# A change to a kernel

A Trainium2 kernel in raw Bass. Each change is traced through the code before it is run; then its result is given, and at the end why.

## The inputs

From the reference program:

~~~python
D_MODEL = 1024
BATCH = 1
SEQ = 512
DEPTH = 2
N_A_LAYERS = DEPTH // 2
N_B_LAYERS = DEPTH - N_A_LAYERS
CHUNK = 128
GMLP_WIDTH = 2 * D_MODEL
GMLP_GROUPS = 16
GMLP_GROUP_DIM = GMLP_WIDTH // GMLP_GROUPS
N_HEADS = 16
HEAD_DIM = D_MODEL // N_HEADS
Q_BLOCK = 128
FFN_HIDDEN = -(-8 * D_MODEL // (3 * 256)) * 256
EPS = 1e-6
DEPTH_2 = 1
D_PLE = 256
M_HEADS = 4
M_QK = 128
M_V = 256
M_WIDTH = M_HEADS * M_V
M_CHUNK = 64
CONV_W = 4
A_HEADS = 8
A_DH = 64
A_WIDTH = A_HEADS * A_DH
IDX_HEADS = 8
IDX_DH = 64
TOPK_MAX = 256
REL_BUCKETS = 32
REL_MAX_DIST = 128
D_MIX = M_WIDTH + A_WIDTH
PROJ_SIZES = [
    M_HEADS * M_QK,
    M_HEADS * M_QK,
    M_WIDTH,
    M_WIDTH,
    M_WIDTH,
    2 * M_HEADS,
    A_WIDTH,
    A_WIDTH,
    A_WIDTH,
    A_WIDTH,
    IDX_HEADS * IDX_DH,
    IDX_DH,
    IDX_HEADS,
]
PROJ_TOTAL = int(sum(PROJ_SIZES))
SPLIT_POINTS = [int(v) for v in np.cumsum(PROJ_SIZES)[:-1]]
_drawn_inputs = setup_inputs
def setup_inputs(seed=0):
    out = dict(first_inputs(seed))
    for name, value in second_inputs(seed + 1).items():
        if name != "x":
            out[name + "_2"] = value
    return out
def setup_inputs(seed=0):
    import zlib
    import numpy as np
    out = dict(_drawn_inputs(seed))
    spreads = {}
    factors = {'pre_mix_g': 2.991,
     'post_ffn_g': 2.735,
     'a_b_in': 8.0,
     'a_ln_g': 8.0,
     'a_ln_b': 48.082,
     'kv_ada_b': 7.92,
     'kv_norm_g': 3.852,
     'k_norm_g': 8.0,
     'b_q_norm_g': 6.575,
     'rel_bias_2': 3.218,
     'm_norm_2': 3.551}
    for name, (base, spread) in spreads.items():
        noise = np.random.default_rng([zlib.crc32(name.encode()), seed]).standard_normal(out[name].shape)
        drawn = base * np.exp(spread * noise) if base else spread * noise
        out[name] = __import__('jax').numpy.asarray(drawn.astype(out[name].dtype))
    for name, factor in factors.items():
        out[name] = (out[name] * factor).astype(out[name].dtype)
    return out
~~~

## The kernel

This version passes the check below. Parts that the changes do not touch are left out, as marked.

~~~python
from contextlib import ExitStack
import numpy as np
import concourse.bass as bass
from concourse import mybir
from concourse.alu_op_type import AluOpType as ALU
F32 = mybir.dt.float32
F32R = mybir.dt.float32r
ACT = mybir.ActivationFunctionType
ds = bass.ds
P = 128
T = 512
NB = T // P
D = 1024
DC = D // P
GW = 2 * D
# ... lines 16 to 18 left out
NH, DH = 16, 64
MH, MQK, MV = 4, 128, 256
AH = 8
IH = 8
# ... lines 23 to 28 left out
KU = 4
# ... lines 30 to 35 left out
ADA_WIDE = 1024
WARM = 10
# ... lines 38 to 46 stand in the diff
def distance_buckets():
    dist = np.maximum(T - 1 - np.arange(UROW), 0)
# ... lines 49 to 85 left out
def build_program(nc, io):
    S = number_stages()
    ctx = ExitStack()
    with ctx:
        def sem(name):
            return ctx.enter_context(nc.semaphore(name))
        base = 16512
        cursor = [base]
        def place(name, shape, dt=F32, at=None):
            size = int(np.prod(shape[1:])) * 4
            if at is None:
                at = cursor[0]
# ... lines 98 to 105 stand in the diff
        w_hi = place("w_hi", [P, RING, KU, COLS], F32R)
        x_tok = place("x_tok", [P, NB, D])
        h_at = cursor[0]
        hh = place("hh", [P, DC, T], F32R)
        hl = place("hl", [P, DC, T], F32R)
        ident = place("ident", [P, P])
# ... lines 112 to 117 left out
        par_b = place("par_b", [P, 112])
        par_c = place("par_c", [P, 80])
        mod = place("mod", [P, 112])
        gain_at = cursor[0]
# ... lines 122 to 129 stand in the diff
        small = place("small", [P, 8])
        warm = place("warm", [P, 1])
# ... lines 132 to 137 left out
        sq = place("sq", [P, 2, T])
# ... lines 139 to 141 left out
        inv_diag = place("inv_diag", [P, NB, P])
        gate_row = place("gate_row", [P, T])
        tmp = place("tmp", [P, 4, T])
        iw = place("iw", [P, NB, IH])
        mt = place("mt", [P, 2, NB, MH])
        kvbf = place("kvbf", [16, 1])
        bgate = place("bgate", [MH, 2])
        rel = place("rel", [REL_BUCKETS, AH])
        best = place("best", [P, 8])
        spacer = place("spacer", [P, 8])
# ... lines 152 to 162 stand in the diff
        y_lo = place("y_lo", [P, NB, GW], F32R, at=ph + 32 * K)
        ada_first = place("ada_first", [P, 2, KU, ADA_HALF], at=ph)
        ada_next = place("ada_next", [P, 1 + len(ADA_DVE), KU, ADA_HALF], at=ph + 32 * K)
        ada_setup = place("ada_setup", [P, 3, ADA_HALF], at=ph + 82 * K)
        x_first = place("x_first", [P, DC, T], at=ph + 16 * K)
        ws_raw = place("ws_raw", [P, 16, P], at=ph)
        row_b = place("row_b", [P, 16, P], at=ph + 16 * K)
# ... lines 170 to 188 left out
            "gate": gate,
# ... lines 190 to 197 stand in the diff
        x_kept = place("x_kept", [P, DC, T], at=ph + 48 * K)
# ... lines 199 to 203 left out
        ixk = place("ixk", [P, T], at=ph + 42 * K)
# ... lines 205 to 207 left out
        az = place("az", [P, 4, T], at=ph + 74 * K)
# ... lines 209 to 215 stand in the diff
        xpad = place("xpad", [P, 2, 516], at=ph + 87 * K + 4608)
# ... lines 217 to 236 left out
        ms = ctx.enter_context(nc.psum_tensor("ms", [P, T], F32))
        ada_ps = ctx.enter_context(nc.psum_tensor("ada_ps", [P, T], F32))
        aux = ctx.enter_context(nc.psum_tensor("aux", [P, 2, T], F32))
# ... lines 240 to 252 left out
        par_in, x_landed, ws_in, b_in_in, q_bias_in, gates_in = (sem(n) for n in (
            "par_in", "x_landed", "ws_in", "b_in_in", "q_bias_in", "gates_in"))
        wf_in, fox_nd_out, xw_in, one_hot_in, rel_u_out, p_landed = (sem(n) for n in (
            "wf_in", "fox_nd_out", "xw_in", "one_hot_in", "rel_u_out", "p_landed"))
        stored, consts, par_t, par_ok, c_ok, xt_ps = (sem(n) for n in (
            "stored", "consts", "par_t", "par_ok", "c_ok", "xt_ps"))
        x_ready, ada_used, ada_ready, ada_sum, ada_half, sq_ready = (sem(n) for n in (
            "x_ready", "ada_used", "ada_ready", "ada_sum", "ada_half", "sq_ready"))
        sum_ready, std_ready, t_ready, h_hi, h_ready = (sem(n) for n in (
            "sum_ready", "std_ready", "t_ready", "h_hi", "h_ready"))
        sg_ready, a_hi, act_ready, ws_masked, wst_ps, wst_ready = (sem(n) for n in (
# ... lines 264 to 271 stand in the diff
            "kq_ready", "sw_zero", "sw_split_hi", "sw_split", "f_ps", "f_read"))
        ls_abs, ls_log, fox_d_ready = (sem(n) for n in (
            "ls_abs", "ls_log", "fox_d_ready"))
        xw_ps, xw_read, iw_ps, ix_ps, ix_relu, ix_added = (sem(n) for n in (
            "xw_ps", "xw_read", "iw_ps", "ix_ps", "ix_relu", "ix_added"))
        xpad_zero, xpad_ready, conv_ready, conv_used, u_ps = (sem(n) for n in (
            "xpad_zero", "xpad_ready", "conv_ready", "conv_used", "u_ps"))
        y_ps = sem("y_ps")
        row_u_ready, dmask_ready, mz_ready, ogate_ready, fg_ready, em_ready = (sem(n) for n in (
            "row_u_ready", "dmask_ready", "mz_ready", "ogate_ready", "fg_ready", "em_ready"))
        mt_ps, mt_ready, mk_scaled, gb_ps, gb_ready, qk_ps = (sem(n) for n in (
# ... lines 283 to 291 left out
        for kind, a in (("fox", fx), ("dsa", dx)):
# ... lines 293 to 309 left out
        def times(eng, n, body, unroll=False, first=0):
# ... lines 311 to 328 left out
        def half_columns(w):
            def src(i, j, k0, nk, dst):
                return [(dst, w[k0 * P:(k0 + nk) * P, T * j:T * (j + 1)].rearrange("(k p) n -> p k n", p=P))]
            return src
        def columns(w, c0, step):
            def src(i, j, k0, nk, dst):
# ... lines 335 to 338 left out
        def gu_src(w):
            wv = w.rearrange("(k p) (a f) -> p k a f", p=P, a=2)
            def src(i, j, k0, nk, dst):
# ... lines 342 to 394 left out
        def load_stage(sp, name, ada=None, unroll=False, skip=0):
            st = S[name]
            def group(i, j):
                load_group(sp, name, i, j)
                if ada:
                    ada(i, j)
            def body(i):
                group(i, 0)
                group(i, 1)
            if skip % 2:
                group(skip // 2, 1)
            first = (skip + 1) // 2
            if unroll or st.iters - first <= 1 or st.per_body % RING:
                for i in range(first, st.iters):
                    body(i)
            else:
                with sp.Fori(first, st.iters) as i:
                    body(i)
# ... lines 413 to 419 left out
        XB_BANKS = [(bank(0), aux[:, 0, :]), (bank(1), aux[:, 1, :]), (aux[:, 0, :], aux[:, 1, :]), (ms[:], ada_ps[:])]
        XT_BANKS = [ms[:], aux[:, 0, :], aux[:, 1, :], bank(2), bank(3)]
# ... lines 422 to 465 left out
        def fox_masks(pool, a, i):
            pool.wait_ge(a["rb_in"][i % 2], 2 * 16 * NB * (i // 2 + 1))
            for e in range(2):
                for b in range(NB):
                    diag = buffer_of(a["mb"], i)[e][:, OFF[b] + b * P:OFF[b] + (b + 1) * P]
                    last = pool.tensor_tensor(diag, diag, tri[:], ALU.add)
# ... lines 472 to 479 left out
        def dsa_masks(pool, a, i):
            for e in range(2):
# ... lines 482 to 490 left out
                for b in range(NB):
                    lo = (NB - 1 - b) * P
                    last = pool.tensor_tensor(buffer_of(a["mb"], i)[e][:, OFF[b]:OFF[b] + WIDTH[b]], a["rb"][:, e, lo:lo + WIDTH[b]],
# ... lines 494 to 662 left out
        def lead(eng, name, split, epilogue, following, unroll=False, started=False):
# ... lines 664 to 716 left out
        def _(sp):
# ... lines 718 to 739 left out
            sp.dma_start(b_in[:], io["a_b_in"][0:1, GW:2 * GW].broadcast_to([P, GW])).then_inc(b_in_in, 16)
            sp.wait_ge(par_t, 3)
            sp.wait_ge(ada_first_ps, 1)
            sp.dma_start(ws_raw[:], io["a_w_s"][0].rearrange("g t s -> t g s")).then_inc(ws_in, 16)
# ... lines 744 to 746 left out
            def par(dst, src, s):
                sp.dma_start(dst, src).then_inc(s, 16)
            par(kvbf[:], io["kv_b_f"].rearrange("(h a) -> h a", a=1), gates_in)
            for a in range(2):
# ... lines 751 to 783 stand in the diff
            load_out("mlp_out", {(0, 4): 16, (0, 6): 17, (1, 0): 18, (1, 2): 19})
# ... lines 785 to 787 left out
            load_stage(sp, "gu0", gu0_ada, unroll=True)
# ... lines 789 to 795 stand in the diff
            gain_load(2)
            load_stage(sp, "q")
            load_group(sp, "gate", 0, 0)
            sp.wait_ge(fox_d_ready, 1)
            sp.dma_start(io["fox_nd"], gl_f[:, 4, :]).then_inc(fox_nd_out, 16)
# ... lines 801 to 808 left out
            load_stage(sp, "fox_out", skip=1)
            load_stage(sp, "gu1")
# ... lines 811 to 817 stand in the diff
            load_stage(sp, "mv")
            sp.wait_ge(row_u_ready, 1)
            def store_rows(h):
                sp.dma_start(io["rel_u"][h:h + 1, 0:REL_COPIES, :], row_u[h:h + 1, :].unsqueeze(1).broadcast_to([1, REL_COPIES, UROW])) \
# ... lines 822 to 846 left out
        def _(act):
# ... lines 848 to 893 left out
            def feature_block(name, b, col, shift, keep):
                c = CH[name] + 2 * b + 1
                src = XB_BANKS[b][1]
# ... lines 897 to 1005 left out
            def head_norm_epilogue(dst, c0):
                def epi(st, i, j):
# ... lines 1008 to 1015 left out
                    act.activation(dst[:, t:t + 2, :], sums(j), ACT.Copy).then_inc(acc_read["act"], 1)
# ... lines 1017 to 1019 left out
            def head_deviation(c):
                for m in range(2):
                    act.wait_ge(hs_ps, c + m + 1)
                    if c >= 2:
                        act.wait_ge(kq_ready, c + m - 1)
# ... lines 1025 to 1031 stand in the diff
                    c = COLS * (2 * i + j)
                    act.activation(dst[:, :, c:c + COLS], sums_tok(j), ACT.Copy).then_inc(acc_read["act"], 1)
# ... lines 1034 to 1076 left out
            def scaled_epilogue(dst, scale):
                def epi(st, i, j):
                    wait_sums(act, st, i, j)
                    t = 4 * i + 2 * j
                    act.activation(dst[:, t:t + 2, :], sums(j), ACT.Copy, scale=scale).then_inc(acc_read["act"], 1)
                return epi
# ... lines 1083 to 1089 stand in the diff
            def conv_epilogue(st, i, j):
                for n in range(IX_STEP * (2 * i + j), IX_STEP * (2 * i + j + 1)):
                    w = WIDTH[1 + n // IH]
# ... lines 1093 to 1125 left out
            run_max = inv_diag[0:MH].rearrange("p b t -> p (b t)")
# ... lines 1127 to 1221 left out
        def _(pool):
            pool.memset(eps[:], EPS)
            pool.memset(ones[:], 1.0)
            pool.memset(ident[:], 0.0)
# ... lines 1226 to 1232 stand in the diff
            pool.drain()
            pool.affine_select(out=ident[:], in_=ident[:], compare_op=ALU.not_equal, fill=1.0, base=0,
                               pattern=[[-1, P]], channel_multiplier=1)
            pool.affine_select(out=tri[:], in_=tri[:], compare_op=ALU.is_ge, fill=NEG, base=0,
# ... lines 1237 to 1244 stand in the diff
                    c = CH[name] + k
                    pool.wait_ge(h_hi, c + 1)
                    pool.tensor_tensor(lo[:, k, :], tmp[:, c % 4, :], hi[:, k, :].bitcast(F32), ALU.subtract).then_inc(h_ready, 1)
            def lo_tokens(k):
                c = CH["y"] + k
                pool.wait_ge(h_hi, c + 1)
                pool.tensor_tensor(y_lo[:, :, k * P:(k + 1) * P], tmp[:, c % 4, :].rearrange("p (b n) -> p b n", b=NB),
                                   y_hi[:, k, :].bitcast(F32).rearrange("p (b n) -> p b n", b=NB), ALU.subtract).then_inc(h_ready, 1)
# ... lines 1253 to 1272 left out
            def mask_weights(st, i, j):
                if (i, j) == (0, 0):
                    pool.wait_ge(ws_in, 16)
                    pool.affine_select(out=ws_raw[:], in_=ws_raw[:], compare_op=ALU.is_ge, fill=0.0, base=0,
                                       pattern=[[0, 16], [-1, P]], channel_multiplier=1).then_inc(ws_masked, 1)
# ... lines 1278 to 1289 left out
            def gu_epilogue(st, i, j):
                f = 2 * i + j
                pool.wait_ge(a_hi, (FC if st.name == "gu1" else 0) + f + 1)
                pool.tensor_tensor(act_lo[:, ds(f, 1), :], tmp[:, 2 + j:3 + j, :], act_hi[:, ds(f, 1), :].bitcast(F32),
                                   ALU.subtract).then_inc(act_ready, 1)
            lead(pool, "gu0", split_lo, gu_epilogue, "down0", started=True)
            output_stage(1, "down0", "k", "hkv", 2)
            pool.memset(wf_raw[:], 0.0).then_inc(sw_zero, 1)
            def low_squares(c0):
                def epi(st, i, j):
                    for m in range(2):
                        pool.wait_ge(hsq_ready, c0 + 4 * i + 2 * j + m + 1)
                        pool.tensor_tensor(sq_lo[:, m, :], sq[:, m, :], sq_hi[:, m, :].bitcast(F32), ALU.subtract).then_inc(hsq_split, 1)
# ... lines 1303 to 1309 stand in the diff
            def first_masks(st, i, j):
# ... lines 1311 to 1364 left out
        def _(pe):
            pe.nop().then_inc(w_used, RING)
            def products(out, pairs, first, last, check=False):
                for n, (w, x) in enumerate(pairs):
                    ins = pe.matmul(out, w, x, start=first and n == 0, stop=last and n == len(pairs) - 1, skip_group_check=check)
                return ins
            def gemm(name, hi, lo, ready, ready0, after=None, unroll=False, second=None, before_chunk=None, n=None, iters=None):
                st = S[name]
                before = STAGES[STAGES.index(st) - 1] if st.group0 else None
                def body(i):
                    for j in range(2):
# ... lines 1376 to 1380 left out
                        for x, (k0, nk) in enumerate(st.units[j]):
                            s = slot_of(st, i, j, x)
                            pe.wait_ge(w_split, unit_no(st, i, j, x) + 1)
                            for kk in range(nk):
# ... lines 1385 to 1388 left out
                                if st.token_major:
                                    for b in range(NB):
                                        blk = slice(b * P, (b + 1) * P)
                                        wh, wl = w_hi[:, s, kk, :], w_lo[:, s, kk, :]
                                        ins = products(sums_tok(j)[:, b, :], ((a_hi[:, k, blk], wh), (a_hi[:, k, blk], wl), (a_lo[:, k, blk], wh)),
                                                       k == 0 and b % 2 == 0, k == kc - 1, True)
                                else:
                                    for m in range(2):
                                        col = slice(m * P, (m + 1) * P)
                                        wh, wl = w_hi[:, s, kk, col], w_lo[:, s, kk, col]
# ... lines 1399 to 1415 left out
            def first_pair(st, before, hi, lo, ready, ready0, after, before_chunk, n):
                for half in range(2):
                    tokens = slice(2 * P * half, 2 * P * (half + 1))
                    for j in range(2):
# ... lines 1420 to 1424 left out
                        for x, (k0, nk) in enumerate(st.units[j]):
# ... lines 1426 to 1428 left out
                            for kk in range(nk):
# ... lines 1430 to 1432 left out
                                for m in range(2):
                                    col = slice(m * P, (m + 1) * P)
                                    wh, wl = w_hi[:, s, kk, col], w_lo[:, s, kk, col]
# ... lines 1436 to 1444 left out
            def out_unit(name, hi, lo, ready, ready0):
                st = S[name]
                def fill(kk):
# ... lines 1448 to 1451 left out
                    wh, wl = wide_slot(w_hi, s)[:, kk, :], wide_slot(w_lo, s)[:, kk, :]
# ... lines 1453 to 1457 left out
            def gemm_out(n, name, hi, lo, ready, ready0, before_chunk=None, free=(), apart=False, begun=0):
# ... lines 1459 to 1461 left out
                def multiply(g, x, kk, b):
                    s, k = slot_of(st, 0, g, x), units[x][0] + kk
                    wh, wl = wide_slot(w_hi, s)[:, kk, :], wide_slot(w_lo, s)[:, kk, :]
# ... lines 1465 to 1642 left out
            def head_squares(c):
                for t in (c, c + 1):
# ... lines 1645 to 1647 left out
                    products(aux[:, t % 2, :], ((head_ones_r[:], sq_hi[:, t % 2, :]), (head_ones_r[:], sq_lo[:, t % 2, :])), True, True).then_inc(hs_ps, 1)
# ... lines 1649 to 1653 left out
            gemm("k", hh, hl, h_ready, CH["hkv"], squares_behind(0), unroll=True, n=1)
            def forget_gates(i, j):
                if (i, j) == (0, 0):
                    head_squares(6)
                if (i, j) == (1, 0):
# ... lines 1659 to 1666 stand in the diff
            gemm("q", hh, hl, h_ready, CH["h2"], squares_behind(8), unroll=True)
            def last_queries(i, j):
# ... lines 1669 to 1674 left out
            def to_features(out, src, k, done_sem):
# ... lines 1676 to 1682 left out
            attention_pe(pe, fx, out_unit("fox_out", og_hi_of, og_lo_of, h_ready, CH["og"]))
            gemm_out(2, "fox_out", og_hi_of, og_lo_of, h_ready, CH["og"], begun=1)
# ... lines 1685 to 1703 stand in the diff
                if k % 2 == 0 or k == 1:
                    return
                n0 = IX_STEP * (2 * i + j) + k - 3
                for n in (n0, n0 + 1):
                    b, h = 1 + n // IH, n % IH
# ... lines 1709 to 1716 left out
            def relative_rows(i, j, k):
                if (i, j, k) == (0, 0, 4):
                    pe.wait_ge(one_hot_in, 16)
                    pe.wait_ge(gates_in, 64)
                    pe.wait_ge(ix_relu, 3 * IH)
                    pe.matmul(aux[0:AH, 0, :], rel[:], one_hot[:, 0:T], start=True, stop=True)
                    pe.matmul(aux[0:AH, 1, 0:UROW - T], rel[:], one_hot[:, T:UROW], start=True, stop=True).then_inc(u_ps, 1)
            gemm("mv", hh, hl, h_ready, CH["h4"], unroll=True, before_chunk=relative_rows)
            gemm("aqk", hh, hl, h_ready, CH["h4"], unroll=True)
            gemm("av", hh, hl, h_ready, CH["h4"], unroll=True)
# ... lines 1727 to 1743 stand in the diff
            gemm("mz", hh, hl, h_ready, CH["h4"], unroll=True, before_chunk=gate_columns)
            pe.nop().then_inc(qk_ps, 1)
            pe.nop().then_inc(num_ps, 1)
            gemm("az", hh, hl, h_ready, CH["h4"], unroll=True)
# ... lines 1748 to 1811 left out
            def last_block(b):
                st = S["ple"]
                for x, (k0, nk) in enumerate(st.units[0]):
                    s = slot_of(st, st.iters - 1, 0, x)
                    pe.wait_ge(w_split, unit_no(st, st.iters - 1, 0, x) + 1)
                    for kk in range(nk):
                        k = k0 + kk
                        wh, wl = w_hi[:, s, kk, :], w_lo[:, s, kk, :]
# ... lines 1820 to 1822 left out
            def last_seconds(blocks):
# ... lines 1824 to 1830 left out
                for b in blocks:
                    for k in range(st.kchunks[1]):
                        wh, wl = w_hi[:, s, k, :], w_lo[:, s, k, :]
# ... lines 1834 to 1844 left out
        def _(dve):
# ... lines 1846 to 1898 left out
            def normed(name, col, shift=None, keep=False, kept=None, kept_sem=None, low=False):
                for k in range(DC):
                    c = CH[name] + k
                    free_tmp(c)
                    if kept is not None:
                        src = kept[:, k, :]
                        if kept_sem is not None:
                            dve.wait_ge(kept_sem, k + 1)
                    else:
                        src = XT_BANKS[k % len(XT_BANKS)]
                        dve.wait_ge(xt_ps, XT[name] + k + 1)
                    if keep:
                        dve.tensor_copy(x_kept[:, k, :], src)
                    dve.tensor_scalar(tmp[:, c % 4, :], src, col[:, k:k + 1], shift[:, k:k + 1] if shift is not None else None,
                                      ALU.mult, ALU.add if shift is not None else ALU.bypass).then_inc(t_ready, 1)
                    if low and k:
# ... lines 1915 to 1922 stand in the diff
                    ins = dve.tensor_tensor(square_sum[:, 4, :], square_sum[:, 0 if g == 1 else 4, :], square_sum[:, g, :], ALU.add)
                    if g == 3:
                        ins.then_inc(sum_ready, 1)
# ... lines 1926 to 1932 stand in the diff
                dve.tensor_scalar(square_sum[:, 2, :], square_sum[:, 0, :], 1.0 / D, EPS, ALU.mult, ALU.add).then_inc(sum_ready, 1)
            def output_tail(n, name, following, dst, col, shift=None, keep=False):
# ... lines 1935 to 1961 left out
                def features(b, k0=0, k1=4):
                    c = CH[name] + 2 * b
                    src = XB_BANKS[b][0]
# ... lines 1965 to 1999 left out
                features(2)
                features(3)
                low_part(2)
                low_part(3)
            dve.wait_ge(c_ok, 1)
            ada_unit(0)
            ada_unit(1)
            for n, (dst, r) in enumerate(((par_a, 112), (par_b, 104), (par_c, 74))):
# ... lines 2008 to 2010 left out
            dve.tensor_tensor(inv_diag[:], ident[:].unsqueeze(1).broadcast_to([P, NB, P]),
                              small[:, 4:8].unsqueeze(2).broadcast_to([P, NB, P]), ALU.mult).then_inc(diag_ready, 1)
# ... lines 2013 to 2019 left out
            normed("h0", scol[:], mod[:, 0:8], kept=x_first, kept_sem=kept_ready, low=True)
# ... lines 2021 to 2024 left out
            def weights_copies(q):
                dve.wait_ge(wst_ps, q + 1)
# ... lines 2027 to 2033 stand in the diff
                                             q_bias[:, g, :], ALU.mult, ALU.add)
            def v_epilogue(st, i, j):
# ... lines 2036 to 2040 left out
                dve.tensor_tensor(v[:, :, c:c + COLS], sums_tok(j), b_in[:, c:c + COLS].unsqueeze(1).broadcast_to([P, NB, COLS]),
                                  ALU.add).then_inc(acc_read["dve"], 1)
# ... lines 2043 to 2045 left out
                    dve.bn_stats(stats[:, b, 2 * i + j, :], v[:, b, c:c + COLS])
# ... lines 2047 to 2060 stand in the diff
                ins = dve.bn_aggr(moments[:, b, :], stats[:, b, :, :].rearrange("p a s -> p (a s)"))
            ins.then_inc(ln_moments, 1)
# ... lines 2063 to 2067 left out
            for g in range(0, GC, V_PART):
                for b in range(NB // 2):
                    part = v[:, b, g * P:(g + V_PART) * P]
                    dve.tensor_scalar(part, part, moments[:, b, 0:1], small[:, 4 + b:5 + b], ALU.subtract, ALU.mult).then_inc(v_norm, 1)
# ... lines 2072 to 2103 left out
                dve.tensor_copy(act_hi[:, ds(f, 1), :], tmp[:, 2 + j:3 + j, :]).then_inc(a_hi, 1)
            def gu0_epilogue(st, i, j):
# ... lines 2106 to 2119 stand in the diff
                    dve.wait_ge(hstd, c + 1)
                    dve.reciprocal(tmp[:, c % 2, :], tmp[:, c % 2, :])
                    dve.drain()
                    dve.scalar_tensor_tensor(dst[:, k, :], dst[:, k, :], gain, tmp[:, c % 2, :], ALU.mult, ALU.mult).then_inc(kq_ready, 1)
            dve.tensor_scalar(qgain[:], par_c[:, 33:34], DH ** -0.5, None, ALU.mult)
            head_norm(k_fox, par_c[:, 32:33], 0)
            def log_forget(f, ab, low, total, n):
# ... lines 2127 to 2130 left out
                dve.tensor_tensor(low, low, ab, ALU.subtract)
                dve.drain()
                rows_n = low.shape[0]
                dve.tensor_tensor_scan(total, ones[0:rows_n, 0:1].broadcast_to([rows_n, T]), low, 0.0, ALU.mult, ALU.add)
# ... lines 2135 to 2141 stand in the diff
            modulation(par_b[:, 8:16], mod[:, 72:80])
            normed("h2", scol[:], mod[:, 64:72], kept=x_kept)
# ... lines 2144 to 2146 left out
            modulation(par_b[:, 40:48], mod[:, 96:104])
            output_tail(2, "h3", "gu1", xs_fox, scol[:], mod[:, 88:96])
            def gu1_body(i):
# ... lines 2150 to 2169 stand in the diff
                part = score[:, OFF[b] - P:OFF[b] - P + WIDTH[b]]
                dve.wait_ge(ix_relu, n + 1)
                if h == 0:
                    dve.tensor_scalar(part, IX_HOMES[n % 4][:, 0:WIDTH[b]], iw[:, b, h:h + 1], None, ALU.mult).then_inc(ix_added, 1)
                else:
                    dve.drain()
                    dve.scalar_tensor_tensor(part, IX_HOMES[n % 4][:, 0:WIDTH[b]], iw[:, b, h:h + 1], part, ALU.mult, ALU.add).then_inc(ix_added, 1)
# ... lines 2177 to 2219 left out
            run_max = inv_diag[0:MH].rearrange("p b t -> p (b t)")
# ... lines 2221 to 2223 left out
            log_forget(sq[0:MH, 1, :], run_max, gate_row[0:MH, :], sq[0:MH, 1, :], 2)
            dve.tensor_tensor(sq[0:MH, 0, :], sq[0:MH, 0, :], sq[0:MH, 1, :], ALU.subtract)
            dve.drain()
# ... lines 2227 to 2233 stand in the diff
            def head_decays(h):
                dve.wait_ge(gb_ps, h + 1)
                dve.wait_ge(m_e_ready, h + 1)
                dve.tensor_copy(tmp[:, 0, :], ms[:])
                dve.drain()
                dve.tensor_tensor(tmp[:, 1, :].rearrange("p (b t) -> p b t", b=NB), tmp[:, 0, :].rearrange("p (b t) -> p b t", b=NB),
                                  tri_t[:].unsqueeze(1).broadcast_to([P, NB, P]), ALU.add).then_inc(gb_ready, 1)
# ... lines 2241 to 2337 left out
def kernel(**inputs):
# ... lines 2339 to 2344 left out
    for name, a in arrays.items():
        io[name.removesuffix("_2") if name in ("w_ple_2", "w_ple_gate_2") else name] = \
            nc.dram_tensor(f"in_{name}", a.shape, F32, kind="ExternalInput").ap()
# ... lines 2348 to 2353 left out
~~~

## The check

Each version is built for the chip and then run in the instruction-level simulator with its race detector on. The run must end, and the outputs must be finite and agree with the reference within bounds. A version can fail by a data race, a semaphore race, a deadlock, NaN or inf, wrong values, a read of memory that it has not written, or a refusal by the build. The simulator fills memory that was never written with NaN and refuses most reads of bytes that still belong to an earlier tile.

## Change 1, to the kernel above

~~~diff
--- before.py
+++ after.py
@@ -38,9 +38,11 @@
 ADA_WIDES = 12
 ADA_SLOTS = 48
 IX_STEP = 6
+IW_ROWS = MH + IH
 V_PART = 4
 TAIL = 4
 UROW = 640
+LO_ROW = 32
 REL_COPIES = 32
 O_MQ, O_MV, O_MO, O_MZ = 0, 1024, 2048, 3072
 O_IF, O_AQ, O_AV, O_AZ, O_IXQ, O_IXK, O_IXW = 4096, 4104, 5128, 5640, 6152, 6664, 6728
@@ -98,8 +100,7 @@
                 cursor[0] += (size + 31) // 32 * 32
             return nc.alloc_sbuf_tensor_at(name, shape, dt, offset=at)
         K = 1024
-        gain_d = nc.dram_tensor("gain_d", (4, D), F32, kind="Internal").ap()
-        row_d = nc.dram_tensor("row_d", (1, GW), F32, kind="Internal").ap()
+        turn_d = nc.dram_tensor("turn_d", (5, 32, P), F32, kind="Internal").ap()
         ring_at = cursor[0]
         raw = place("raw", [P, RING, KU, COLS])
         w_lo = place("w_lo", [P, RING, KU, COLS], F32R, at=ring_at)
@@ -122,8 +123,8 @@
         gain_row = place("gain_row", [P, D])
         square_sum = place("square_sum", [P, 5, NB])
         scol = place("scol", [P, 8])
-        bcol = place("bcol", [P, 8])
-        row_sum = place("row_sum", [P, 16])
+        turn_in = place("turn_in", [P, 32])
+        turn_out = place("turn_out", [P, 32])
         c_act = place("c_act", [P, 8])
         eps = place("eps", [P, 1])
         qgain = place("qgain", [P, 1])
@@ -152,11 +153,13 @@
         negmax = place("negmax", [P, 2, NB])
         rowsum = place("rowsum", [P, 2, NB])
         rowinv = place("rowinv", [P, 2, NB])
-        sel = place("sel", [MH, MH, P])
+        sel = place("sel", [P, MH, P], F32R)
         ph = cursor[0]
         room = 229344 - ph
-        assert room >= 98 * K, room
+        assert room >= 99 * K, room
         ada_raw = place("ada_raw", [P, 2, ADA_WIDE], at=ph + 88 * K)
+        sel_raw = place("sel_raw", [P, MH, P], at=ph + 96 * K)
+        gate_parts = place("gate_parts", [P, T], F32R, at=ph + 97 * K)
         u = place("u", [P, GC, T], at=ph)
         y_hi = place("y_hi", [P, GC, T], F32R, at=ph)
         v = place("v", [P, NB, GW], at=ph + 32 * K)
@@ -190,8 +193,7 @@
         }
         gl_f = place("gl_f", [16, 5, T], at=ph + 84 * K)
         wf_raw = place("wf_raw", [P, DC, P], at=ph + 68 * K)
-        wf_lo = place("wf_lo", [P, DC, P], F32R, at=ph + 68 * K)
-        wf_hi = place("wf_hi", [P, DC, P], F32R, at=ph + 72 * K)
+        wf = place("wf", [P, DC, P], F32R, at=ph + 72 * K)
         og_hi = place("og_hi", [P, DC, T], F32R, at=ph)
         og_lo = place("og_lo", [P, DC, T], F32R, at=ph + 16 * K)
         xs_fox = place("xs_fox", [P, NB, D], at=ph + 48 * K)
@@ -209,7 +211,7 @@
         dmask = place("dmask", [P, 1280], at=ph + 82 * K)
         score = place("score", [P, 1152], at=ph + 87 * K)
         p_in = place("p_in", [P, NB, DPLE], at=ph + 82 * K)
-        XW, X_IF, X_FG, X_IW = 2 * P, P, P + 32, P + 64
+        XW, X_IF, X_IW, X_FG = P, 64, 64 + MH, 96
         xw_raw = place("xw_raw", [P, DC, XW], at=ph)
         xw_lo = place("xw_lo", [P, DC, XW], F32R, at=ph)
         xw_hi = place("xw_hi", [P, DC, XW], F32R, at=ph + 87 * K)
@@ -264,8 +266,7 @@
             "sg_ready", "a_hi", "act_ready", "ws_masked", "wst_ps", "wst_ready"))
         v_added, v_gelu, ln_moments, ln_std, v_norm = (sem(n) for n in (
             "v_added", "v_gelu", "ln_moments", "ln_std", "v_norm"))
-        row_ready, row_moved, gain_col, gain_moved = (sem(n) for n in (
-            "row_ready", "row_moved", "gain_col", "gain_moved"))
+        turned, turn_stored, spread = (sem(n) for n in ("turned", "turn_stored", "spread"))
         mix_ps, mix_read, hsq_ready, hs_ps, hstd = (sem(n) for n in (
             "mix_ps", "mix_read", "hsq_ready", "hs_ps", "hstd"))
         kq_ready, sw_zero, sw_split_hi, sw_split, f_ps, f_read = (sem(n) for n in (
@@ -751,33 +752,36 @@
                 par(bgate[:, a:a + 1], io["b_gate_2"][0, a * MH:(a + 1) * MH].rearrange("(h a) -> h a", a=1), gates_in)
             par(rel[:], io["rel_bias_2"], gates_in)
             ada_slot_load(sp, 0)
-            def gain_store(n):
-                sp.wait_ge(gain_col, n + 1)
-                with nc.allow_non_contiguous_dma(reason="a column per feature chunk"):
-                    sp.dma_start(gain_d[n].rearrange("(k p) -> p k", p=P), bcol[:]).then_inc(gain_moved, 16)
+            def turn_store(n):
+                sp.wait_ge(turned, n + 1)
+                sp.dma_start(turn_d[n].rearrange("c (q j) -> q c j", q=4), turn_out[:]).then_inc(turn_stored, 16)
+            def row_load():
+                sp.wait_ge(turn_stored, 16)
+                sp.dma_start(row_b[:].rearrange("p g t -> p (g t)"),
+                             turn_d[0:1, 0:16].rearrange("a c n -> a (c n)").broadcast_to([P, GW])).then_inc(spread, 16)
             def gain_load(n):
-                sp.wait_ge(gain_moved, 32 * n + 16)
-                sp.dma_start(gain_row[:], gain_d[n:n + 1, :].broadcast_to([P, D])).then_inc(gain_moved, 16)
+                sp.wait_ge(turn_stored, 16 * (n + 2))
+                sp.dma_start(gain_row[:], turn_d[n + 1:n + 2, 0:DC].rearrange("a c n -> a (c n)").broadcast_to([P, D])).then_inc(spread, 16)
             def rows_beside_v(i, j):
+                if (i, j) == (2, 0):
+                    turn_store(0)
+                if (i, j) == (2, 1):
+                    row_load()
+            def gain_beside_u(i, j):
+                if (i, j) == (1, 0):
+                    turn_store(1)
                 if (i, j) == (1, 1):
-                    sp.wait_ge(row_ready, 1)
-                    with nc.allow_non_contiguous_dma(reason="a column per group"):
-                        sp.dma_start(row_d[0].rearrange("(g t) -> t g", t=P), row_sum[:]).then_inc(row_moved, 16)
-                if (i, j) == (2, 0):
-                    sp.wait_ge(row_moved, 16)
-                    sp.dma_start(row_b[:].rearrange("p g t -> p (g t)"), row_d.broadcast_to([P, GW])).then_inc(row_moved, 16)
-                if (i, j) == (3, 1):
-                    gain_store(0)
+                    gain_load(0)
             load_stage(sp, "mlp_v", rows_beside_v, skip=2, unroll=True)
-            load_stage(sp, "mlp_u", lambda i, j: gain_load(0) if (i, j) == (0, 0) else None, unroll=True)
+            load_stage(sp, "mlp_u", gain_beside_u, unroll=True)
             def load_out(name, slots, gain=None):
                 st = S[name]
                 for g in range(2):
                     for x in range(len(st.units[g])):
                         load_unit(sp, st, src_of[name], 0, g, x)
-                        if gain and (g, x) == (0, 4):
-                            gain_store(gain)
-                        if gain and (g, x) == (0, 6):
+                        if gain and (g, x) == (1, 0):
+                            turn_store(gain + 1)
+                        if gain and (g, x) == (1, 3):
                             gain_load(gain)
                         if (g, x) in slots:
                             ada_slot_load(sp, slots[g, x])
@@ -789,7 +793,7 @@
             ada_slot_load(sp, 19 + S["gu0"].groups)
             load_out("down0", {(0, 4 + n): 42 + n for n in range(6)}, gain=1)
             load_stage(sp, "k")
-            gain_store(2)
+            turn_store(3)
             sp.wait_ge(sw_zero, 1)
             sp.dma_start(wf_raw[:, :, 0:NH], io["kv_w"][:, 2 * D:2 * D + NH].rearrange("(k p) n -> p k n", p=P)).then_inc(wf_in, 16)
             load_stage(sp, "v")
@@ -811,7 +815,7 @@
             load_out("down1", {}, gain=3)
             load_stage(sp, "ixq")
             sp.wait_ge(sw_zero, 2)
-            for c, o, n in ((0, O_IXK, 64), (64, O_IXK, 64), (X_IF, O_IF, MH), (X_FG, O_IF + MH, MH), (X_IW, O_IXW, IH)):
+            for c, o, n in ((0, O_IXK, 64), (X_IF, O_IF, MH), (X_IW, O_IXW, IH), (X_FG, O_IF + MH, MH)):
                 sp.dma_start(xw_raw[:, :, c:c + n], w2[:, o:o + n].rearrange("(k p) n -> p k n", p=P)).then_inc(xw_in, 16)
             sp.dma_start(one_hot[:], io["one_hot"]).then_inc(one_hot_in, 16)
             load_stage(sp, "mqk")
@@ -1025,7 +1029,7 @@
                     act.activation(tmp[:, m, :], aux[:, m, :], ACT.Sqrt, bias=eps[:], scale=1.0 / DH).then_inc(hstd, 1)
             lead(act, "k", split_hi, head_norm_epilogue(k_fox, 0), "v", unroll=True, started=True)
             act.wait_ge(wf_in, 16)
-            act.activation(wf_hi[:], wf_raw[:], ACT.Copy).then_inc(sw_split_hi, 1)
+            act.activation(wf[:], wf_raw[:], ACT.Copy).then_inc(sw_split_hi, 1)
             def tokens_epilogue(dst):
                 def epi(st, i, j):
                     wait_sums(act, st, i, j)
@@ -1083,7 +1087,7 @@
             def ixq_epilogue(st, i, j):
                 scaled_epilogue(ixq, 64.0 ** -0.5)(st, i, j)
                 if j == 0:
-                    act.wait_ge(xw_in, 16 * 5)
+                    act.wait_ge(xw_in, 16 * 4)
                     for k in (0, KU):
                         act.activation(xw_hi[:, k:k + KU, :], xw_raw[:, k:k + KU, :], ACT.Copy).then_inc(sw_split_hi, 1)
             lead(act, "ixq", split_hi, ixq_epilogue, "mqk", unroll=True, started=True)
@@ -1226,7 +1230,7 @@
             pool.memset(head_ones[:], 0.0)
             pool.memset(tri[:], 0.0)
             pool.memset(tri_t[:], 0.0)
-            pool.memset(sel[:], 0.0)
+            pool.memset(sel_raw[:], 0.0)
             pool.drain()
             for half in range(2):
                 pool.memset(head_ones[64 * half:64 * half + 64, 64 * half:64 * half + 64], 1.0)
@@ -1237,8 +1241,11 @@
                                pattern=[[-1, P]], channel_multiplier=1)
             pool.affine_select(out=tri_t[:], in_=tri_t[:], compare_op=ALU.is_ge, fill=NEG, base=0,
                                pattern=[[1, P]], channel_multiplier=-1)
-            pool.affine_select(out=sel[:], in_=sel[:], compare_op=ALU.not_equal, fill=-1.0, base=0,
-                               pattern=[[-1, MH], [0, P]], channel_multiplier=1)
+            for r in (0, LO_ROW):
+                pool.affine_select(out=sel_raw[:], in_=sel_raw[:], compare_op=ALU.not_equal, fill=-1.0, base=-r,
+                                   pattern=[[-1, MH], [0, P]], channel_multiplier=1)
+                pool.drain()
+            pool.tensor_copy(sel[:], sel_raw[:])
             pool.drain().then_inc(consts, 1)
             def lo_chunks(name, n, hi, lo, k0=0):
                 for k in range(k0, k0 + n):
@@ -1303,7 +1310,7 @@
                 return epi
             lead(pool, "k", split_lo, low_squares(0), "v", unroll=True, started=True)
             pool.wait_ge(sw_split_hi, 1)
-            pool.tensor_tensor(wf_lo[:], wf_raw[:], wf_hi[:].bitcast(F32), ALU.subtract).then_inc(sw_split, 1)
+            pool.tensor_tensor(wf[:, :, LO_ROW:LO_ROW + NH], wf_raw[:, :, 0:NH], wf[:, :, 0:NH].bitcast(F32), ALU.subtract).then_inc(sw_split, 1)
             lead(pool, "v", split_lo, nothing, "q", unroll=True)
             lo_chunks("h2", DC, hh, hl)
             lead(pool, "q", split_lo, low_squares(8), "gate", unroll=True)
@@ -1659,8 +1666,7 @@
                     pe.wait_ge(sw_split, 1)
                     pe.wait_ge(hstd, 8)
                     for k in range(DC):
-                        ins = products(aux[:, 0, :], ((wf_hi[:, k, :], hh[:, k, :]), (wf_hi[:, k, :], hl[:, k, :]), (wf_lo[:, k, :], hh[:, k, :])),
-                                       k == 0, k == DC - 1)
+                        ins = products(aux[:, 0, :], ((wf[:, k, :], hh[:, k, :]), (wf[:, k, :], hl[:, k, :])), k == 0, k == DC - 1)
                     ins.then_inc(f_ps, 1)
             gemm("v", hh, hl, h_ready, CH["hkv"], forget_gates, unroll=True)
             pe.wait_ge(f_read, 1)
@@ -1685,19 +1691,18 @@
             gemm("gu1", hh, hl, h_ready, CH["h3"], n=2)
             gemm_out(3, "down1", act_hi_of, act_lo_of, act_ready, FC + 2, apart=True)
             gemm("ixq", hh, hl, h_ready, CH["h4"], unroll=True, n=3)
-            for n in range(2):
-                for k in range(DC):
-                    if n == 0 and k % KU == 0:
-                        pe.wait_ge(sw_split, 2 + k // KU)
-                    wh, wl = xw_hi[:, k, n * P:(n + 1) * P], xw_lo[:, k, n * P:(n + 1) * P]
-                    ins = products(aux[:, n, :], ((wh, hh[:, k, :]), (wh, hl[:, k, :]), (wl, hh[:, k, :])), k == 0, k == DC - 1)
+            for k in range(DC):
+                if k % KU == 0:
+                    pe.wait_ge(sw_split, 2 + k // KU)
+                wh, wl = xw_hi[:, k, :], xw_lo[:, k, :]
+                ins = products(aux[:, 0, :], ((wh, hh[:, k, :]), (wh, hl[:, k, :]), (wl, hh[:, k, :])), k == 0, k == DC - 1)
             ins.then_inc(xw_ps, 1)
+            rows_iw = slice(X_IF, X_IF + IW_ROWS)
             def indexer_beside(i, j, k):
                 if (i, j, k) == (0, 0, 3):
                     pe.wait_ge(xw_read, 1)
-                    rows_iw = slice(X_IW - P, X_IW - P + IH)
                     for b in range(NB):
-                        ins = pe.transpose(ms[:, b * IH:(b + 1) * IH], sq[rows_iw, 0, b * P:(b + 1) * P], ident[rows_iw, rows_iw])
+                        ins = pe.transpose(ms[:, b * IW_ROWS:(b + 1) * IW_ROWS], sq[rows_iw, 0, b * P:(b + 1) * P], ident[rows_iw, rows_iw])
                     ins.then_inc(iw_ps, 1)
                 if (i, j, k) == (0, 0, 3):
                     pe.wait_ge(acc_read["act"], S["mqk"].read0 + 2)
@@ -1727,17 +1732,16 @@
             gemm("mo", hh, hl, h_ready, CH["h4"], unroll=True)
             def head_gates(h):
                 pe.wait_ge(gb_ready, h + 1)
-                pe.matmul(ms[:], sel[:, h, :], inv_diag[0:MH].rearrange("p b t -> p (b t)"), start=True, stop=True).then_inc(gb_ps, 1)
+                pe.matmul(ms[:], sel[:, h, :], gate_parts[:], start=True, stop=True).then_inc(gb_ps, 1)
             def gate_columns(i, j, k):
-                if (i, j) == (1, 0):
-                    if k == 0:
-                        pe.wait_ge(em_ready, 1)
-                        pe.wait_ge(row_u_ready, 1)
-                    n, b = divmod(k, NB)
-                    src = (sq[0:MH, 0, :], gate_row[0:MH, :])[n]
-                    ins = pe.matmul(ada_ps[:, k * MH:(k + 1) * MH], src[:, b * P:(b + 1) * P], ident[0:MH, 0:MH], start=True, stop=True)
-                    if k == 2 * NB - 1:
-                        ins.then_inc(mt_ps, 1)
+                if (i, j, k) == (1, 0, 4):
+                    pe.wait_ge(em_ready, 1)
+                    pe.wait_ge(row_u_ready, 1)
+                    for n, src in enumerate((sq[0:MH, 0, :], gate_row[0:MH, :])):
+                        for b in range(NB):
+                            c = (n * NB + b) * MH
+                            ins = pe.transpose(ada_ps[:, c:c + MH], src[:, b * P:(b + 1) * P], ident[0:MH, 0:MH])
+                    ins.then_inc(mt_ps, 1)
                 if (i, j, k) == (1, 1, 4):
                     pe.wait_ge(mt_ready, 1)
                     head_gates(0)
@@ -1915,8 +1919,14 @@
                         low_chunk(k - 1)
                 if low:
                     low_chunk(DC - 1)
-            def gain_columns(gain, gate_col):
-                dve.tensor_tensor(bcol[:], gate_col, gain, ALU.mult).then_inc(gain_col, 1)
+            def columns_turned(n):
+                if n:
+                    dve.wait_ge(turn_stored, 16 * n)
+                dve.drain()
+                dve.transpose(turn_out[:], turn_in[:]).then_inc(turned, 1)
+            def gain_columns(n, gain, gate_col):
+                dve.tensor_tensor(turn_in[:, 0:DC], gate_col, gain, ALU.mult)
+                columns_turned(n + 1)
             def add_square_sums(n, g):
                 dve.wait_ge(sq_ready, 8 * n + 2 * g + 2)
                 if g:
@@ -1926,7 +1936,7 @@
                     else:
                         dve.drain()
             def first_products(n):
-                dve.wait_ge(gain_moved, 32 * (n + 1))
+                dve.wait_ge(spread, 16 * (n + 2))
                 for b in range(NB):
                     dve.wait_ge(sq_ready, 8 * n + b + 1)
                     dve.tensor_tensor(OUT_BANKS[0][b], OUT_BANKS[0][b], gain_row[:, 0:T], ALU.mult)
@@ -2027,7 +2037,7 @@
                 dve.tensor_copy(ws_t[:, 4 * q:4 * q + 4, :].rearrange("p g t -> p (g t)"), (aux[:, 0, :], aux[:, 1, :], ms[:], ada_ps[:])[q]) \
                     .then_inc(wst_ready, 1)
             def token_bias(q):
-                dve.wait_ge(row_moved, 32)
+                dve.wait_ge(spread, 16)
                 for n in range(4):
                     g = 4 * q + n
                     dve.scalar_tensor_tensor(q_bias[:, g, :], row_b[:, g, :], par_c[:, 50 + g:51 + g],
@@ -2047,14 +2057,14 @@
                 if (i, j) == (0, 1):
                     for q in range(4):
                         weights_copies(q)
-                    dve.tensor_reduce(row_sum[:], ws_raw[:], mybir.AxisListType.X, ALU.add).then_inc(row_ready, 1)
-                if (i, j) == (1, 1):
+                    dve.tensor_reduce(turn_in[:, 0:16], ws_raw[:], mybir.AxisListType.X, ALU.add)
+                    columns_turned(0)
+                if (i, j) == (3, 0):
                     dve.wait_ge(q_bias_in, 16)
-                    for q in range(3):
+                    for q in range(4):
                         token_bias(q)
                 if (i, j) == (2, 1):
-                    token_bias(3)
-                    gain_columns(par_b[:, 16:24], mod[:, 16:24])
+                    gain_columns(0, par_b[:, 16:24], mod[:, 16:24])
             each_group("mlp_v", v_epilogue)
             dve.drain()
             for b in range(NB):
@@ -2106,14 +2116,14 @@
                 ada_slot(20 + 2 * i + j)
                 gated(st, 0, i, j)
             each_group("gu0", gu0_epilogue)
-            gain_columns(par_b[:, 48:56], mod[:, 40:48])
+            gain_columns(1, par_b[:, 48:56], mod[:, 40:48])
             for slot in range(42, ADA_SLOTS):
                 ada_slot(slot)
             wide_finish(ADA_WIDES - 1)
             first_products(1)
             modulation(par_b[:, 64:72], mod[:, 56:64])
             output_tail(1, "hkv", "k", xs_down, scol[:], mod[:, 48:56], keep=True)
-            gain_columns(par_b[:, 24:32], mod[:, 80:88])
+            gain_columns(2, par_b[:, 24:32], mod[:, 80:88])
             def head_norm(dst, gain, c0):
                 for k in range(DC):
                     c = c0 + k
@@ -2135,7 +2145,9 @@
                 dve.drain()
             dve.wait_ge(f_ps, 1)
             dve.wait_ge(gates_in, 64)
-            dve.tensor_scalar(gl_f[:, 0, :], aux[0:NH, 0, :], kvbf[:], None, ALU.add).then_inc(f_read, 1)
+            dve.tensor_copy(gl_f[:, 1, :], aux[LO_ROW:LO_ROW + NH, 0, :])
+            dve.drain()
+            dve.scalar_tensor_tensor(gl_f[:, 0, :], aux[0:NH, 0, :], kvbf[:], gl_f[:, 1, :], ALU.add, ALU.add).then_inc(f_read, 1)
             dve.drain()
             log_forget(gl_f[:, 0, :], gl_f[:, 1, :], gl_f[:, 2, :], gl_f[:, 3, :], 1)
             dve.tensor_scalar(gl_f[:, 4, :], gl_f[:, 3, :], -1.0, None, ALU.mult).then_inc(fox_d_ready, 1)
@@ -2150,20 +2162,21 @@
                 for j in range(2):
                     gated(S["gu1"], 1, i, j)
             times(dve, S["gu1"].iters, gu1_body)
-            gain_columns(par_b[:, 56:64], mod[:, 104:112])
+            gain_columns(3, par_b[:, 56:64], mod[:, 104:112])
             first_products(3)
             output_tail(3, "h4", "ixq", xs_down, par_b[:, 72:80])
             dve.wait_ge(xw_ps, 1)
-            dve.tensor_copy(ixk[:], aux[:, 0, :])
-            rows_iw = slice(X_IW - P, X_IW - P + IH)
-            dve.tensor_scalar(sq[rows_iw, 0, :], aux[rows_iw, 1, :], IH ** -0.5, None, ALU.mult)
+            rows_iw = slice(X_IF, X_IF + IW_ROWS)
+            dve.tensor_scalar(sq[rows_iw, 0, :], aux[rows_iw, 0, :], IH ** -0.5, None, ALU.mult)
+            for half in range(2):
+                dve.tensor_copy(ixk[64 * half:64 * half + 64, :], aux[0:64, 0, :])
             for m, c in enumerate((X_IF, X_FG)):
-                dve.tensor_copy(sq[0:MH, m, :], aux[c - P:c - P + MH, 1, :])
+                dve.tensor_copy(sq[0:MH, m, :], aux[c:c + MH, 0, :])
             dve.memset(mv[:, :, :, MV:MV + 1], 1.0)
             dve.memset(xpad[:, :, 0:3], 0.0).then_inc(xpad_zero, 1)
             dve.drain().then_inc(xw_read, 1)
             dve.wait_ge(iw_ps, 1)
-            dve.tensor_copy(iw[:].rearrange("p b h -> p (b h)"), ms[:, 0:NB * IH])
+            dve.tensor_copy(iw[:], ms[:, 0:NB * IW_ROWS].rearrange("p (b h) -> p b h", b=NB)[:, :, MH:IW_ROWS])
             dve.drain()
             def add_head(n):
                 b, h = 1 + n // IH, n % IH
@@ -2227,7 +2240,12 @@
             dve.tensor_tensor_scan(run_max, sq[0:MH, 0, :], sq[0:MH, 0, :], 0.0, ALU.max, ALU.max)
             dve.drain()
             dve.tensor_tensor(gate_row[0:MH, :], run_max, sq[0:MH, 1, :], ALU.add).then_inc(fg_ready, 1)
-            dve.nop().then_inc(gb_ready, 1)
+            dve.memset(gate_parts[:].bitcast(F32), 0.0)
+            dve.drain()
+            dve.tensor_copy(gate_parts[0:MH, :], run_max)
+            dve.drain()
+            dve.tensor_tensor(gate_parts[LO_ROW:LO_ROW + MH, :], run_max, gate_parts[0:MH, :].bitcast(F32), ALU.subtract)
+            dve.drain().then_inc(gb_ready, 1)
             dve.wait_ge(mt_ps, 1)
             dve.tensor_copy(mt[:].rearrange("p n b h -> p (n b h)"), ada_ps[:, 0:2 * NB * MH]).then_inc(mt_ready, 1)
             dve.drain()
~~~

### Trace

1. The hunks in order.
- Constants: `IW_ROWS` = 12, `LO_ROW` = 32.
- DRAM: `gain_d` and `row_d` become `turn_d` (5, 32, 128).
- SBUF: `bcol` and `row_sum` become `turn_in` and `turn_out`, each [P, 32]. `sel` becomes F32R on 128 partitions. `sel_raw` is at 96K, `gate_parts` at 97K, and the room asserted is 99K. `wf_lo`/`wf_hi` become one `wf`. `XW` halves to 128 with X_IF 64, X_IW 68, X_FG 96.
- Semaphores: `turned`, `turn_stored`, `spread` replace four.
- SP: new stores and loads beside mlp_v, mlp_u, down0, k and down1; four xw DMAs.
- ACT: copy into `wf`; wait 64 on `xw_in`.
- Pool: `sel` construction; low part into `wf[:, :, 32:48]`.
- PE: two forget-gate products, one xw pass, 12-row transposes, `gate_parts` matmul, regrouped gate transposes.
- DVE: `columns_turned`, `gain_columns(n, ...)`, later token bias, folded forget gates, new xw reads, `gate_parts` writes.

2. Layout of the turned columns. The DVE transpose works in 32x32 blocks (the Trainium skill's VectorE page says so). Thus `turn_out[32q+c, j]` = `turn_in[32q+j, c]`. The store view `"c (q j) -> q c j"` puts it at `turn_d[n, c, 32q+j]`, so row c holds column c over all 128 partitions. `turn_d[0:1, 0:16]` gives 16*128 = 2048 values and `[0:DC]` gives 1024. The mapping is right. The DMA pairs a (4,32,32) view with a (128,32) tile; counts agree at 4096, and the printed lines do not show whether the builder wants equal shapes.

3. Semaphore counts for it. Trip 0: `columns_turned(0)` makes `turned` 1, `turn_store(0)` makes `turn_stored` 16, and `row_load` waits 16 and makes `spread` 16. Gain 0: DVE waits 16, `turned` 2, store at mlp_u (1,0) gives 32, `gain_load(0)` waits 16*2, `spread` 32, and `first_products(0)` waits 32. Gain 3: DVE waits 64, `turned` 5, `turn_store(4)` gives 80, load waits 80, `spread` 80, wait 16*5. Only one store is ever outstanding between full waits, so no increments mix. `turn_d` has rows 0 to 4, all in bounds.

4. Is `turn_out` overwritten under a store? `dve.wait_ge(turn_stored, 16 * n)` precedes every later transpose, and it is the full count of all earlier stores. That closes it.

5. Who writes `turn_in`? The transpose is `dve.transpose(turn_out[:], turn_in[:])`, reading columns 0 to 31. The writers are `dve.tensor_reduce(turn_in[:, 0:16], ...)` and `dve.tensor_tensor(turn_in[:, 0:DC], ...)`. The name is new, so every write under it must be in the diff. The pool setup there clears `sel_raw`, `head_ones`, `tri`, `tri_t`, and never `turn_in`. Columns 16 to 31, 64 bytes in each of 128 partitions, have no writer before the first transpose in mlp_v (0,1).
Could another name cover those bytes? `turn_in` is placed from the cursor after `gain_row` (4096 bytes), `square_sum` (80, padded to 96) and `scol` (32), so it begins 4224 bytes past `gain_at`. No printed tile placed with `at=` reaches it. A left-out one at `gain_at` would need over 4 KiB to do so.
The unwritten values land in `turn_out` rows 16 to 31 of each block and `turn_d[n, 16:32]`. The loads take only rows 0:16 or 0:8, so they never reach an output. The read itself still happens, on every schedule, and so does the SP read of the copied values.

6. Token bias now runs at (3,0). `row_b` is at 16K to 24K, inside `u`. A u group writes 4 KiB, so `row_b` begins at u group 4. DVE does its token bias before the (3,1) accumulator read, and u group (0,1) needs that bank, so group 4 comes after. The wait `spread` >= 16 is fed by SP at (2,1). DVE at (2,1) waits for the store issued at SP (2,0), which needs only DVE (0,1). No cycle is seen there.

7. Is the down0 gain in time? SP stores at (1,0), after the ada slots of (0,4) to (0,9), and DVE computes the gain before those slots. `first_products(1)` then waits on the load at (1,3). Whether ACT needs DVE before splitting unit (1,3) is in left-out lines; nothing printed closes a cycle.

8. Forget gates. ACT copies the whole zero-filled `wf_raw` into `wf`; Pool waits `sw_split_hi` 1 and writes columns 32 to 47; PE waits `sw_split` 1. Output rows 0:16 are the high part and 32:48 the low. `gl_f[:, 1, :]` gets the low rows, a drain follows, and the sum takes just one PSUM tensor, which respects the PSUM page's one-input rule. It closes.

9. Xw pass. Columns 0:64, 64:68, 68:76 and 96:100 come from four DMAs, and 16*4 matches. DVE reads `aux` from partitions 0, 64 and 96, all quadrant starts. The transposes give 4*12 = 48 columns in `ms`, and `[:, :, MH:IW_ROWS]` takes the eight indexer columns. `ixk` is written in two 64-row halves and drained. It closes.

10. Gate broadcast. `sel_raw` gets -1 at partition h and 32+h, with drains between, then a copy into `sel`. `gate_parts` is cleared whole, high goes to rows 0:4 and low to 32:36, with drains and then `gb_ready`. The two SBUF inputs of the subtraction start in quadrant 0. The sum is -(hi+lo), as before. Here the unused rows are cleared, unlike step 5. `sel_raw` 96K to 98K starts where `ada_raw` ends. Late tenants near 97K are partly left out.

11. Gate transposes move to (1,0,4) after the same two waits; eight 4-column outputs and one increment. `mt_ps` still reaches 1.

12. Weighing. The layout, counts and splits hold. The one fault found is step 5: the first block transpose reads 16 columns that no printed line writes, on every schedule. The values are discarded later, so finite outputs would be right if the read were tolerated. The check names such a read as a failure, and NaN carried into `turn_out` and `turn_d` is the second way to meet the same fault. The forecast is a stop at that first transpose, with the doubt resting on a hidden alias or on tolerance of the NaN.

Verdict before the run: it reads memory that it has not written, or goes out of bounds (chance of passing: 30 in 100).

### Result

The version read memory that it had not written, or went out of bounds.

~~~text
RuntimeError: Attempt to read data for sbuf tensor turn_in_68 (id: 25) accessed memory that's partially uninitialized
~~~

## Trying a fix

Step 5 found this fault: the message's `turn_in_68` is `turn_in`, "partially uninitialized" because columns 16 to 31 have no writer. The repair must fill them before the first transpose. A DVE memset there needs no new semaphore, and the drain in `columns_turned` orders it.

~~~diff
--- before.py
+++ after.py
@@ -2058,4 +2058,5 @@
                     for q in range(4):
                         weights_copies(q)
+                    dve.memset(turn_in[:, 16:32], 0.0)
                     dve.tensor_reduce(turn_in[:, 0:16], ws_raw[:], mybir.AxisListType.X, ALU.add)
                     columns_turned(0)
~~~

The memset and the reduce write disjoint columns that together cover `turn_in`, and the drain precedes the transpose, so all 32 columns are defined and `turn_out` with them. Later gains rewrite only columns 0 to 7, so the zeros last. No count or space total moves. The remaining risk is a second fault that the early stop hid, in the gate, indexer or forget-gate hunks, or a wait cycle in left-out lines. Chance of passing: 77 in 100.

The patched version passed the check.

The run confirms that, with columns 16 to 31 written, the program ends within bounds, although the patched version was not run on a chip. The patch cures the fault: before the first transpose `turn_in` has a writer for all 32 columns. It adds no wait or drain and gives up no part of the change, at the cost of one extra DVE instruction. It changes no value that the loads use, because they take only rows 0:16 or 0:8 of a `turn_d` entry; it only defines the bytes that the transpose reads besides. The other hunks passed only together; none was tested alone.

## Why change 1 failed

The deciding rule is the check's own: a VectorE read of SBUF that touches bytes never written is refused, whether or not its result is used. The 32x32 block behaviour, which makes the transpose need the full width, comes from the Trainium skill's VectorE page. Before the change the staging tiles fitted their data: the reduce filled all 16 columns of `row_sum`, and the multiply all 8 of `bcol`, before each was stored. By the code's indices stray bytes would reach no output, so only the checker objects; neither version was run on a chip.

The trace in hindsight. The forecast was right, and by the real cause. Steps 5 and 12 decide the case and hold, the alias count included: 4096 + 96 + 32 = 4224 bytes. The patched version, which adds only the memset, settles in the simulator the doubts left open: the (4,32,32) view against the (128,32) tile in step 2, the possible cycle at down0 in step 7, and the late tenants near 97K in step 10. Steps 7 and 10 rested partly on left-out lines. Step 12's doubt about a hidden alias or a tolerated read is settled by the message: the read was refused. The trace named no second fault, and the run of the patched version showed none.

To carry over. When a change adds a staging tile that an instruction reads whole, such as the input of a 32x32 block transpose, compare the bytes written before the first such read with all the bytes it reads, even where the surplus is thrown away afterwards.
